# Head normalisation: column-halved PSUM sums and logarithms in `head_sums` and `head_roots`

A Trainium2 kernel in raw Bass, reviewed for correctness before it was run.

## The reference

~~~python
import jax, jax.numpy as jnp
from jax import lax
import numpy as np
D_MODEL = 1024
BATCH = 1
SEQ = 512
DEPTH = 2
N_A_LAYERS = DEPTH // 2
N_B_LAYERS = DEPTH - N_A_LAYERS
LRU_WIDTH = D_MODEL * 3 // 2
LRU_BLOCKS = 16
LRU_BLOCK_W = LRU_WIDTH // LRU_BLOCKS
CONV_WIDTH = 4
LRU_C = 8.0
N_Q_HEADS = 16
N_KV_HEADS = 2
GROUP = N_Q_HEADS // N_KV_HEADS
HEAD_DIM = 64
ATT_WIDTH = N_Q_HEADS * HEAD_DIM
WINDOW = 128
BLOCK = 128
EPS = 1e-6
def rmsnorm(x, g):
    x32 = x.astype(jnp.float32)
    y = x32 * lax.rsqrt(jnp.mean(x32 * x32, axis=-1, keepdims=True) + EPS)
    return (y * g.astype(jnp.float32)).astype(x.dtype)
def causal_depthwise_conv(u, w, b):
    r = u.shape[-1]
    out = lax.conv_general_dilated(
        u, w.astype(u.dtype)[:, None, :], window_strides=(1,),
        padding=[(CONV_WIDTH - 1, 0)],
        dimension_numbers=("NWC", "WIO", "NWC"),
        feature_group_count=r)
    return out + b.astype(u.dtype)
def _linear_combine(c1, c2):
    a1, b1 = c1
    a2, b2 = c2
    return a1 * a2, a2 * b1 + b2
def rglru_layer(x, norm_g, w_in, conv_w, conv_b, wr, br, wi, bi, lam, w_out):
    bsz, seq, _ = x.shape
    h = rmsnorm(x, norm_g)
    u = h @ w_in
    xb, gate = u[..., :LRU_WIDTH], u[..., LRU_WIDTH:]
    xb = causal_depthwise_conv(xb, conv_w, conv_b)
    xs = xb.reshape(bsz, seq, LRU_BLOCKS, LRU_BLOCK_W)
    r = jax.nn.sigmoid((jnp.einsum('bshi,hij->bshj', xs, wr).reshape(bsz, seq, LRU_WIDTH) + br).astype(jnp.float32))
    i = jax.nn.sigmoid((jnp.einsum('bshi,hij->bshj', xs, wi).reshape(bsz, seq, LRU_WIDTH) + bi).astype(jnp.float32))
    log_a = -LRU_C * r * jax.nn.softplus(-lam.astype(jnp.float32))
    a = jnp.exp(log_a)
    b = jnp.sqrt(-jnp.expm1(2.0 * log_a)) * (i * xb.astype(jnp.float32))
    _, hs = lax.associative_scan(_linear_combine, (a, b), axis=1)
    y = hs.astype(x.dtype) * jax.nn.silu(gate)
    return x + y @ w_out
def sliding_window_sink_attention(q, k, v, sinks):
    bsz, seq = q.shape[0], q.shape[1]
    nb = seq // BLOCK
    qb = q.reshape(bsz, nb, BLOCK, N_KV_HEADS, GROUP, HEAD_DIM)
    def band(t):
        cur = t.reshape(bsz, nb, BLOCK, N_KV_HEADS, HEAD_DIM)
        prev = jnp.concatenate([jnp.zeros_like(cur[:, :1]), cur[:, :-1]], axis=1)
        return jnp.concatenate([prev, cur], axis=2)
    kb, vb = band(k), band(v)
    scale = HEAD_DIM ** -0.5
    s = jnp.einsum('bnqkgd,bnskd->bnkgqs', qb, kb).astype(jnp.float32) * scale
    qi = jnp.arange(BLOCK)[:, None] + BLOCK
    kj = jnp.arange(2 * BLOCK)[None, :]
    dist = qi - kj
    abs_k = jnp.arange(nb)[:, None, None] * BLOCK - BLOCK + kj[None]
    valid = (dist >= 0)[None] & (dist < WINDOW)[None] & (abs_k >= 0)
    slopes = jnp.exp2(-8.0 * jnp.arange(1, N_Q_HEADS + 1, dtype=jnp.float32) / N_Q_HEADS)
    slopes = slopes.reshape(N_KV_HEADS, GROUP)
    alibi = -slopes[:, :, None, None] * dist.astype(jnp.float32)[None, None]
    s = jnp.where(valid[None, :, None, None], s + alibi[None, None], -jnp.inf)
    sink = sinks.astype(jnp.float32).reshape(N_KV_HEADS, GROUP)[None, None, :, :, None, None]
    m = jnp.maximum(jnp.max(s, axis=-1, keepdims=True), sink)
    p = jnp.exp(s - m)
    denom = jnp.sum(p, axis=-1, keepdims=True) + jnp.exp(sink - m)
    p = (p / denom).astype(v.dtype)
    o = jnp.einsum('bnkgqs,bnskd->bnqkgd', p, vb)
    return o.reshape(bsz, seq, ATT_WIDTH)
def swa_layer(x, k, v, norm_g, w_in, q_norm_g, sinks, w_out):
    bsz, seq, _ = x.shape
    h = rmsnorm(x, norm_g)
    u = h @ w_in
    q, gate = u[..., :ATT_WIDTH], u[..., ATT_WIDTH:]
    q = rmsnorm(q.reshape(bsz, seq, N_Q_HEADS, HEAD_DIM), q_norm_g)
    o = sliding_window_sink_attention(q, k, v, sinks)
    y = o * jax.nn.silu(gate)
    return x + y @ w_out
def first_inputs(seed: int = 0) -> dict:
    key = jax.random.key(seed)
    ks = jax.random.split(key, 20)
    nA, nB, R, D = N_A_LAYERS, N_B_LAYERS, LRU_WIDTH, D_MODEL
    f32 = jnp.float32
    nrm = lambda k, shape, s: jax.random.normal(k, shape, f32) * s
    x = jax.random.normal(ks[0], (BATCH, SEQ, D), f32)
    a_norm_g = 1.0 + nrm(ks[1], (nA, D), 0.02)
    a_w_in = nrm(ks[2], (nA, D, 2 * R), D ** -0.5)
    a_conv_w = nrm(ks[3], (nA, CONV_WIDTH, R), CONV_WIDTH ** -0.5)
    a_conv_b = nrm(ks[4], (nA, R), 0.01)
    a_gate_r_w = nrm(ks[5], (nA, LRU_BLOCKS, LRU_BLOCK_W, LRU_BLOCK_W), LRU_BLOCK_W ** -0.5)
    a_gate_r_b = nrm(ks[6], (nA, R), 0.01)
    a_gate_i_w = nrm(ks[7], (nA, LRU_BLOCKS, LRU_BLOCK_W, LRU_BLOCK_W), LRU_BLOCK_W ** -0.5)
    a_gate_i_b = nrm(ks[8], (nA, R), 0.01)
    a8 = jax.random.uniform(ks[9], (nA, R), f32, 0.9, 0.999)
    a0 = a8 ** (1.0 / LRU_C)
    a_lambda = jnp.log(a0) - jnp.log1p(-a0)
    a_w_out = nrm(ks[10], (nA, R, D), R ** -0.5)
    kv_norm_g = 1.0 + nrm(ks[11], (D,), 0.02)
    w_kv = nrm(ks[12], (D, 2 * N_KV_HEADS * HEAD_DIM), D ** -0.5)
    k_norm_g = 1.0 + nrm(ks[13], (HEAD_DIM,), 0.02)
    b_norm_g = 1.0 + nrm(ks[14], (nB, D), 0.02)
    b_w_in = nrm(ks[15], (nB, D, 2 * ATT_WIDTH), D ** -0.5)
    q_norm_g = 1.0 + nrm(ks[16], (nB, HEAD_DIM), 0.02)
    sinks = nrm(ks[17], (nB, N_Q_HEADS), 0.5)
    b_w_out = nrm(ks[18], (nB, ATT_WIDTH, D), ATT_WIDTH ** -0.5)
    return {"x": x, "a_norm_g": a_norm_g, "a_w_in": a_w_in, "a_conv_w": a_conv_w,
            "a_conv_b": a_conv_b, "a_gate_r_w": a_gate_r_w, "a_gate_r_b": a_gate_r_b,
            "a_gate_i_w": a_gate_i_w, "a_gate_i_b": a_gate_i_b, "a_lambda": a_lambda,
            "a_w_out": a_w_out, "kv_norm_g": kv_norm_g, "w_kv": w_kv, "k_norm_g": k_norm_g,
            "b_norm_g": b_norm_g, "b_w_in": b_w_in, "q_norm_g": q_norm_g, "sinks": sinks,
            "b_w_out": b_w_out}
def first_block(x, a_norm_g, a_w_in, a_conv_w, a_conv_b, a_gate_r_w, a_gate_r_b,
              a_gate_i_w, a_gate_i_b, a_lambda, a_w_out, kv_norm_g, w_kv, k_norm_g,
              b_norm_g, b_w_in, q_norm_g, sinks, b_w_out):
    bsz, seq, _ = x.shape
    k = v = None
    for layer in range(DEPTH):
        if layer < N_A_LAYERS:
            l = layer
            x = rglru_layer(x, a_norm_g[l], a_w_in[l], a_conv_w[l], a_conv_b[l],
                            a_gate_r_w[l], a_gate_r_b[l], a_gate_i_w[l], a_gate_i_b[l],
                            a_lambda[l], a_w_out[l])
            if layer == N_A_LAYERS - 1:
                kv = rmsnorm(x, kv_norm_g) @ w_kv
                kv = kv.reshape(bsz, seq, 2, N_KV_HEADS, HEAD_DIM)
                k = rmsnorm(kv[:, :, 0], k_norm_g)
                v = kv[:, :, 1]
        else:
            l = layer - N_A_LAYERS
            x = swa_layer(x, k, v, b_norm_g[l], b_w_in[l], q_norm_g[l], sinks[l], b_w_out[l])
    return x
DEPTH_2 = 1
GRID_W = 64
A_HEADS = D_MODEL // (2 * HEAD_DIM)
A_KV_HEADS = A_HEADS // 4
A_WINDOW = 128
A_BLOCK = 128
B_HEADS = D_MODEL // (2 * HEAD_DIM)
B_KH_MAX = 8
B_KW = 16
D_FF = 4 * D_MODEL
A_WIDTH = A_HEADS * HEAD_DIM
A_KV_WIDTH = A_KV_HEADS * HEAD_DIM
B_WIDTH = B_HEADS * HEAD_DIM
IN_WIDTH = A_WIDTH + 2 * A_KV_WIDTH + 3 * B_WIDTH + 2 * D_MODEL
def rms_norm(x, g):
    xf = x.astype(jnp.float32)
    var = jnp.mean(xf * xf, axis=-1, keepdims=True)
    return (xf * lax.rsqrt(var + EPS)).astype(x.dtype) * g
def alibi_slopes(n):
    return 2.0 ** (-8.0 * jnp.arange(1, n + 1, dtype=jnp.float32) / n)
def windowed_gqa(q, k, v, sink):
    b, s, _, d = q.shape
    nb = s // A_BLOCK
    grp = A_HEADS // A_KV_HEADS
    qb = q.reshape(b, nb, A_BLOCK, A_KV_HEADS, grp, d)
    pad = ((0, 0), (A_BLOCK, A_BLOCK), (0, 0), (0, 0))
    kp = jnp.pad(k, pad)
    vp = jnp.pad(v, pad)
    slopes = alibi_slopes(A_HEADS).reshape(A_KV_HEADS, grp)
    sink_f = sink.astype(jnp.float32).reshape(A_KV_HEADS, grp)
    scale = d ** -0.5
    def block(i):
        qi = qb[:, i]
        ki = lax.dynamic_slice_in_dim(kp, i * A_BLOCK, 3 * A_BLOCK, axis=1)
        vi = lax.dynamic_slice_in_dim(vp, i * A_BLOCK, 3 * A_BLOCK, axis=1)
        q_pos = i * A_BLOCK + jnp.arange(A_BLOCK)
        k_pos = (i - 1) * A_BLOCK + jnp.arange(3 * A_BLOCK)
        dist = jnp.abs(q_pos[:, None] - k_pos[None, :])
        valid = (dist <= A_WINDOW) & (k_pos[None, :] >= 0) & (k_pos[None, :] < s)
        sc = jnp.einsum('bqkgd,bskd->bkgqs', qi, ki).astype(jnp.float32) * scale
        sc = sc - slopes[:, :, None, None] * dist.astype(jnp.float32)
        sc = jnp.where(valid, sc, -jnp.inf)
        sink_col = jnp.broadcast_to(sink_f[None, :, :, None, None], sc.shape[:-1] + (1,))
        p = jax.nn.softmax(jnp.concatenate([sc, sink_col], axis=-1), axis=-1)[..., :-1]
        return jnp.einsum('bkgqs,bskd->bqkgd', p.astype(v.dtype), vi)
    out = lax.map(block, jnp.arange(nb))
    return jnp.moveaxis(out, 0, 1).reshape(b, s, A_WIDTH)
def neighborhood_attn(q, k, v, rpb):
    b, s, h, d = q.shape
    rows = s // GRID_W
    kh = min(B_KH_MAX, rows)
    qg = q.reshape(b, rows, GRID_W, h, d)
    kg = k.reshape(b, rows, GRID_W, h, d)
    vg = v.reshape(b, rows, GRID_W, h, d)
    cols = jnp.arange(GRID_W)
    col_start = jnp.clip(cols - B_KW // 2, 0, GRID_W - B_KW)
    col_idx = col_start[:, None] + jnp.arange(B_KW)[None, :]
    dc = col_idx - cols[:, None] + (B_KW - 1)
    rpb_f = rpb.astype(jnp.float32)
    scale = d ** -0.5
    def row(r):
        r0 = jnp.clip(r - kh // 2, 0, rows - kh)
        kr = lax.dynamic_slice_in_dim(kg, r0, kh, axis=1)
        vr = lax.dynamic_slice_in_dim(vg, r0, kh, axis=1)
        kn = kr[:, :, col_idx]
        vn = vr[:, :, col_idx]
        qr = lax.dynamic_index_in_dim(qg, r, axis=1, keepdims=False)
        sc = jnp.einsum('bchd,brckhd->bhcrk', qr, kn).astype(jnp.float32) * scale
        dr = r0 + jnp.arange(kh) - r + (B_KH_MAX - 1)
        bias = rpb_f[:, dr[:, None, None], dc[None, :, :]]
        sc = sc + jnp.transpose(bias, (0, 2, 1, 3))[None]
        p = jax.nn.softmax(sc.reshape(b, h, GRID_W, kh * B_KW), axis=-1)
        p = p.reshape(b, h, GRID_W, kh, B_KW).astype(v.dtype)
        return jnp.einsum('bhcrk,brckhd->bchd', p, vn)
    out = lax.map(row, jnp.arange(rows))
    return jnp.moveaxis(out, 0, 1).reshape(b, s, B_WIDTH)
def second_inputs(seed: int = 0) -> dict:
    key = jax.random.key(seed)
    ks = jax.random.split(key, 14)
    f32 = jnp.float32
    def nrm(k, shape, scale):
        return jax.random.normal(k, shape, f32) * scale
    return {
        "x": nrm(ks[0], (BATCH, SEQ, D_MODEL), 1.0),
        "norm_mix": 1.0 + nrm(ks[1], (DEPTH_2, D_MODEL), 0.02),
        "w_in": nrm(ks[2], (DEPTH_2, D_MODEL, IN_WIDTH), D_MODEL ** -0.5),
        "b_gate": nrm(ks[3], (DEPTH_2, 2 * D_MODEL), 0.01),
        "sink": nrm(ks[4], (DEPTH_2, A_HEADS), 0.5),
        "rpb": nrm(ks[5], (DEPTH_2, B_HEADS, 2 * B_KH_MAX - 1, 2 * B_KW - 1), 0.1),
        "w_proj_a": nrm(ks[6], (DEPTH_2, A_WIDTH, D_MODEL), A_WIDTH ** -0.5),
        "w_proj_b": nrm(ks[7], (DEPTH_2, B_WIDTH, D_MODEL), B_WIDTH ** -0.5),
        "w_out": nrm(ks[8], (DEPTH_2, D_MODEL, D_MODEL), D_MODEL ** -0.5),
        "norm_mlp": 1.0 + nrm(ks[9], (DEPTH_2, D_MODEL), 0.02),
        "w_up": nrm(ks[10], (DEPTH_2, D_MODEL, D_FF), D_MODEL ** -0.5),
        "w_down": nrm(ks[11], (DEPTH_2, D_FF, D_MODEL), D_FF ** -0.5),
        "norm_final": 1.0 + nrm(ks[12], (D_MODEL,), 0.02),
    }
def second_block(x, norm_mix, w_in, b_gate, sink, rpb, w_proj_a, w_proj_b, w_out,
              norm_mlp, w_up, w_down, norm_final):
    b, s, _ = x.shape
    sizes = [A_WIDTH, A_KV_WIDTH, A_KV_WIDTH, B_WIDTH, B_WIDTH, B_WIDTH, D_MODEL, D_MODEL]
    offsets = [int(o) for o in np.cumsum(sizes)[:-1]]
    for l in range(DEPTH_2):
        h = rms_norm(x, norm_mix[l])
        z = h @ w_in[l]
        q_a, k_a, v_a, q_b, k_b, v_b, g_a, g_b = jnp.split(z, offsets, axis=-1)
        y_a = windowed_gqa(q_a.reshape(b, s, A_HEADS, HEAD_DIM),
                           k_a.reshape(b, s, A_KV_HEADS, HEAD_DIM),
                           v_a.reshape(b, s, A_KV_HEADS, HEAD_DIM), sink[l])
        y_b = neighborhood_attn(q_b.reshape(b, s, B_HEADS, HEAD_DIM),
                                k_b.reshape(b, s, B_HEADS, HEAD_DIM),
                                v_b.reshape(b, s, B_HEADS, HEAD_DIM), rpb[l])
        gates = jax.nn.sigmoid((jnp.concatenate([g_a, g_b], axis=-1) + b_gate[l])
                               .astype(jnp.float32)).astype(x.dtype)
        merged = (gates[..., :D_MODEL] * (y_a @ w_proj_a[l])
                  + gates[..., D_MODEL:] * (y_b @ w_proj_b[l]))
        x = x + merged @ w_out[l]
        h2 = rms_norm(x, norm_mlp[l])
        x = x + jnp.square(jax.nn.relu(h2 @ w_up[l])) @ w_down[l]
    return rms_norm(x, norm_final)
def setup_inputs(seed=0):
    out = dict(first_inputs(seed))
    for name, value in second_inputs(seed + 1).items():
        if name != "x":
            out[name + "_2"] = value
    return out
def reference(
    x, a_norm_g, a_w_in, a_conv_w, a_conv_b, a_gate_r_w, a_gate_r_b, a_gate_i_w, a_gate_i_b,
    a_lambda, a_w_out, kv_norm_g, w_kv, k_norm_g, b_norm_g, b_w_in, q_norm_g, sinks, b_w_out,
    norm_mix_2, w_in_2, b_gate_2, sink_2, rpb_2, w_proj_a_2, w_proj_b_2, w_out_2, norm_mlp_2,
    w_up_2, w_down_2, norm_final_2,
):
    x = first_block(
        x, a_norm_g, a_w_in, a_conv_w, a_conv_b, a_gate_r_w, a_gate_r_b, a_gate_i_w, a_gate_i_b,
        a_lambda, a_w_out, kv_norm_g, w_kv, k_norm_g, b_norm_g, b_w_in, q_norm_g, sinks,
        b_w_out,
    )
    return second_block(
        x, norm_mix_2, w_in_2, b_gate_2, sink_2, rpb_2, w_proj_a_2, w_proj_b_2, w_out_2,
        norm_mlp_2, w_up_2, w_down_2, norm_final_2,
    )
_drawn_inputs = setup_inputs
def setup_inputs(seed=0):
    import zlib
    import numpy as np
    out = dict(_drawn_inputs(seed))
    spreads = {}
    factors = {'a_norm_g': 5.0,
     'a_gate_r_b': 8.0,
     'a_gate_i_b': 8.0,
     'kv_norm_g': 8.0,
     'k_norm_g': 8.0,
     'b_norm_g': 8.0,
     'q_norm_g': 8.0,
     'sinks': 27.527,
     'norm_mix_2': 8.0,
     'b_gate_2': 200.0,
     'sink_2': 8.0,
     'rpb_2': 43.338,
     'norm_mlp_2': 25.368,
     'norm_final_2': 22.863}
    for name, (base, spread) in spreads.items():
        noise = np.random.default_rng([zlib.crc32(name.encode()), seed]).standard_normal(out[name].shape)
        drawn = base * np.exp(spread * noise) if base else spread * noise
        out[name] = __import__('jax').numpy.asarray(drawn.astype(out[name].dtype))
    for name, factor in factors.items():
        out[name] = (out[name] * factor).astype(out[name].dtype)
    return out
~~~

## The kernel before

This version passed the check below.

Parts that the change does not touch are left out, as marked.

~~~python
import concourse.bass as bass
from concourse import mybir
from contextlib import ExitStack
import numpy as np
F = mybir.dt.float32
R = mybir.dt.float32r
ACT = mybir.ActivationFunctionType
ALU = mybir.AluOpType
S = 512
D = 1024
KD = 8
LW = 1536
NBLK = 4
UT = 8
NRAW = 3
NHL = 4
KH = 4
ROUNDS = 4
BIG = 1.0e30
LOG_AND_EXP = "natural_log_exp_and_others"
EXP_AND_TANH = "exp_and_others"
BW = 96
PIECE = [slice(32 * m, 32 * m + 32) for m in range(3)]
# ... lines 24 to 30 left out
CHANNELS = channel_order()
PAR = {}
PAR_N = 0
# ... lines 34 to 37 left out
CST = {}
CST_N = 0
# ... lines 40 to 46 left out
PARTS = ("P1", "P1", "P5", "P5", "P6", "P6", "P3", "P3", "P7", "P7", "P2", "P2", "P4", "P4")
REGION = {"P1": (0, 1), "P6": (0, 1), "P7": (0, 1), "P4": (0, 1), "P5": (2, 3), "P3": (2, 3), "P2": (4, 5)}
OPENS = ("P1", "P5", "P2")
FORM = {"P1": 0, "P4": 1, "P2": 2, "P5": 3, "P7": 4, "P6": 5, "P3": 6}
ADDS_TO = {"P1": "11", "P5": "22", "P6": "12", "P3": "12", "P7": "22", "P2": "11", "P4": "21"}
PLACE = {"11": (2, 0), "12": (2, 1), "21": (0, 0), "22": (0, 1)}
# ... lines 53 to 232 left out
def build(nc, xT, wst, wcr, par, cst, nbias, msk, wdn, fin, out):
    ctx = ExitStack()
    with ctx:
        def sem(n):
            return ctx.enter_context(nc.semaphore(n))
        def sb(n, shape, dt=F, c=ctx):
            return c.enter_context(nc.sbuf_tensor(n, shape, dt))
# ... lines 240 to 273 left out
        bank = [ctx.enter_context(nc.psum_tensor(f"ps{i}", [128, 512], F))[:, :] for i in range(8)]
# ... lines 275 to 313 left out
        ybl = sb("ybl", [128, 4, S], R, ph)
        gu_c = [sb("gu3", [128, S], F, ph)[:, :], sq[1]]
        th_c = [sb(f"th3{i}", [128, S], F, ph)[:, :] for i in range(2)]
        qa = sb("qa", [128, 4, S], F, ma)
# ... lines 318 to 351 left out
        warm_done, tile_done, nb_done = (sem(n) for n in ("warm_done", "tile_done", "nb_done"))
        hsum_done, swap_in = sem("hsum_done"), sem("swap_in")
        sums_in, hq_done, hl_done, nh_done, nl_done = (sem(n) for n in ("sums_in", "hq_done", "hl_done", "nh_done", "nl_done"))
        vturn_done, score_done, turn_done, prod_done = (sem(n) for n in ("vturn_done", "score_done", "turn_done", "prod_done"))
        hi_done, xh_done, kvh_done, sq_done, ln_done, rstd_done = (
            sem(n) for n in ("hi_done", "xh_done", "kvh_done", "sq_done", "ln_done", "rstd_done"))
        exp_lam, ci_done, xsh_done, th_done, gate_read, a_done, t_done, c_done, yh_done = (
            sem(n) for n in ("exp_lam", "ci_done", "xsh_done", "th_done", "gate_read", "a_done", "t_done",
                             "c_done", "yh_done"))
        hln_done, hrq_done, v_done, exp_done, es1_done, pta_done, o_done = (
            sem(n) for n in ("hln_done", "hrq_done", "v_done", "exp_done", "es1_done", "pta_done", "o_done"))
        rstd8_done, y2h_done, gt_done, mh_done, fsq_done, fh_done = (
            sem(n) for n in ("rstd8_done", "y2h_done", "gt_done", "mh_done", "fsq_done", "fh_done"))
# ... lines 365 to 381 left out
        def P_(n, i=None, j=None):
# ... lines 383 to 385 left out
            return part[:, a + i:a + (i + 1 if j is None else j)]
        def C_(n, i=None):
            a, b = CST[n]
            return cstt[:, a:b] if i is None else cstt[:, a + i:a + i + 1]
        def drvc(a, b):
            return drv[:, a:b]
        ident = C_("ident")
        lo, hi = slice(0, 64), slice(64, 128)
        x_part = [0, 1, 2, 2, 3, 3, 4, 4]
        def x_at(k):
            return 80 + S * k
        first_parts = [slice(0, 384), slice(384, 1024)]
        def blk(n):
            return slice(n * 128, n * 128 + 128)
        A_X = end["silu", 11] + 1
        A_END = end["wa", 7] + 1
        B_X = end["bq", 15] + 1
        B_END = end["wb", 7] + 1
        C_X = end["z", 33] + 1
        C_END = end["wc", 7] + 1
        STARTS = [0, A_END, B_END, C_END]
        DRV_ALL = 8
        UP_AT = [ch.units[form_no[r, "P1", 0] - 2 * KH][1] for r in range(ROUNDS)]
        DN_END = [end["dn", r, "P4", 1] + 1 for r in range(ROUNDS)]
# ... lines 410 to 420 left out
        V_NO = {("v1",): 1, ("va",): 2, ("vt", 0): 3, ("vt", 1): 4, ("vt", 2): 5, ("vt", 3): 6}
# ... lines 422 to 453 left out
        def unit_split(q, v):
            q.wait_ge(hi_done, v + 2)
            q.wait_ge(lo_done, v + 2)
        D1, D2 = C_("D1"), C_("D2")
        jobs, t_no, u_no, pack_no = [], 0, 0, 0
        copies, copied, bank_read = {"act": 0, "dve": 0}, {}, {}
# ... lines 460 to 469 left out
        for c in range(4):
            for half in range(2):
                jobs.append(dict(kind="n", c=c, half=half, k0=0, nk=2))
        for m, job in enumerate(jobs):
            first = {"s": 0, "w": 16, "n": 24}[job["kind"]]
            job["no"], job["first"], job["t0"] = m, first, t_no
# ... lines 476 to 490 left out
        ONE_TURN = ("s", "n")
        SIDE = (*range(10, 16), *range(24, 32))
        PAIRED = ('s', 'n')
        SETS = {"s": (0, 16, A_END + 44.5, 0.84), "w": (16, 24, B_END + 52.3, 1.28), "n": (24, 32, B_END + 145.3, 1.6)}
# ... lines 495 to 533 left out
            return ring[x % len(ring)], len(ring)
        def stat_(m, which, a, b):
            return stat[:, which, 4 * (m % 2) + a:4 * (m % 2) + b]
        def grid_block(ap, i):
            if i < 3:
                return ap.rearrange("p (r c) -> p r c", r=8)[:, :, 8 + 16 * i:24 + 16 * i]
            return ap.rearrange("p (r s c) -> p r s c", r=8, s=8)[:, :, 0:8:7, :]
        def grid_inner(ap):
            return ap.rearrange("p (r c) -> p r c", r=8)[:, :, 8:56].rearrange("p r (b c) -> p b r c", b=3)
        def grid_keys(ap):
            return ap.rearrange("p (r b c) -> p b r c", r=8, b=4)
        def key_block(i, kb):
            return (i + kb) if i < 3 else 3 * kb
        def keys(job):
            return slice(job["k0"] * 128, (job["k0"] + job["nk"]) * 128)
        NORM_AT = [22.0, A_END + 13.2, B_END + 9.8, C_END + 9.8, 4000.0]
        SPLIT, LOW_BY_VECTOR = 9, 5
        X_AT = [-8.0, -3.2, 1.0, 1.5, 8.0, 8.5, 9.0, 9.5]
        SQ_AT = [-2.0, -1.0, 6.0, 7.0, 10.0, 11.0, 12.0, 13.0]
        UNIT_AT = {1: 4.0, 2: 8.7, 3: 16.0, 4: 23.0}
        LOW_AFTER = {u: 1.6 for u in range(1, 5)}
        LOW_AFTER[2] = 0.5
        for u in range(5, 32):
            UNIT_AT[u] = ch.units[u][1] - (15.0, 18.0, 17.0, 17.0, 17.0, 23.0, 18.0, 15.0, 18.0, 17.0, 15.0, 15.0, 21.0, 17.0, 13.0, 15.0, 13.0, 15.0, 13.0, 13.0, 15.0, 15.0, 17.0, 18.0, 15.0, 15.0, 15.0)[u - 5]
            LOW_AFTER[u] = 2.25
        for u in range(len(UNIT_AT) + 1, n_units):
            if u < form_no[0, "P1", 0]:
                UNIT_AT[u] = max(ch.units[u][1] - 20.0, UNIT_AT[u - 1] + 5.0)
            else:
                late = {("P5", 1): 3.2, ("P4", 1): -1.5}.get(ch.units[u][0][2:], 0.0)
                UNIT_AT[u] = max(ch.units[u - NHL][2] + 2.0 + late, UNIT_AT[u - 1] + 3.2)
        UNIT_AT[48] += 1.5
        for u, late in enumerate((0.0, 0.0, 0.0, 0.0, 0.0, 0.0, 0.0, 0.0, 0.0, 0.0, 0.0, 0.0, 0.0, 0.0, 0.0, -1.5, -4.5, 0.0, 3.0, 3.0, 0.0, -4.5, -4.5, 0.0, 4.5, 4.5)):
            UNIT_AT[32 + u] += late
        HEAD_CHUNKS = [("kv", 0), ("bq", 0), ("bq", 1), ("bq", 2), ("bq", 3), ("bq", 4), ("bq", 5), ("bq", 6), ("bq", 7)]
        HEAD_U = [qu[0]] + [q1[:, c, :] for c in range(8)]
        def head_tick(i):
            return ev_at[HEAD_CHUNKS[i]]
        def sum_tick(i):
            return head_tick(i) + (5.2 if i == 0 else 3.6 if i == 4 else 4.6 if i < LOW_BY_VECTOR else 7.0)
        def head_bank(i):
            return bank[2 if i > 4 else TB[1] if i % 2 else PV]
        SUMS = {1: "wa", 2: "wb", 3: "wc"}
        def gate_tick(c):
            return end["gi", c] + (2.2, 4.2, 7.2)[c % 3]
        def root_tick(g):
            return gate_tick(3 * g + 2) + (5.5, 5.5, 4.0, 1.5)[g]
        def scan_tick(c):
            g, m = c // 3, c % 3
            return ev_at["silu", c + 3] + (0.3, 0.3, 0.3)[m] if g < 3 else root_tick(g) + 3.5 + 3.5 * m
        def y_tick(c):
            done = [step_at["prod", m, jobs[m]["nk"] - 1] for m in (7, 15)]
            return max(ev_at["bq", 8 + c] + 2.4, done[c // 4] + 1.4 + (1.1 if c > 3 else 6.0) * (c % 4))
        FINAL = ROUNDS - 1
        def row_done(q, n, half):
            p = {(1, 1): "P3", (1, 0): "P2", (0, 1): "P7", (0, 0): "P4"}[n // 2, half]
            q.wait_ge(ev_done, ev_no(("dn", FINAL, p, n % 2)))
        def row_tick(n, half):
            if half:
                return ev_at["dn", FINAL, "P3" if n > 1 else "P7", 1] + 1.2
            return ev_at["dn", FINAL, "P2" if n > 1 else "P4", n % 2] + 1.0
        def x_turned(q):
            q.wait_ge(xturn_done, 4)
            q.wait_ge(xl_done, 32)
            q.wait_ge(xh_done, 32)
            q.wait_ge(sq_done, 41)
        block = ctx.enter_context(nc.Block())
        @block.sync
        def _(e):
            q = Stream(e)
            def weights():
                for w in range(wst.shape[0]):
                    if w == 0:
                        yield -75
                        e.dma_start(raw_t[:, 0, first_parts[0]], wst[0, :, first_parts[0]]).then_inc(raw_first, 16)
                        continue
                    yield (-64, -60)[w - 1] if w < NRAW else ch.units[ring[w]][1] - 40.0
                    if w >= NRAW:
                        unit_split(q, ring[w - NRAW])
                    e.dma_start(raw_t[:, w % NRAW, :], wst[w, :, :]).then_inc(raw_in[w % NRAW], 16)
            def downs():
                for r in range(ROUNDS):
                    for n, (b, quarter, kk) in enumerate([(b11, 11, 0), (b12, 12, 0), (b11, 11, 1), (b12, 12, 1),
                                                          (b22, 22, 0), (b22, 22, 1), (b21, 21, 0), (b21, 21, 1)]):
                        yield UP_AT[r] + 6.0 + 5.0 * n
# ... lines 619 to 625 left out
            def gains():
                yield UP_AT[1] + 3.0
                q.wait_ge(sum_done, 28)
                for h in range(2):
                    e.dma_start(sq[h], fin[:, 512 * h:512 * h + 512]).then_inc(fin_in, 16)
            def starts():
                yield -72
# ... lines 633 to 676 left out
            def stores():
                yield 5000
                for i, n in enumerate((2, 3, 0)):
                    q.wait_ge(out_dve, i + 1)
                    q.wait_ge(out_pool, i + 1)
# ... lines 682 to 687 left out
        def _(e):
# ... lines 689 to 697 left out
            def gates_cross(g):
                q.wait_ge(cross_in[g % 2], 16 * (g // 2 + 1))
                q.wait_ge(piece_done, 3 * g + 3)
                for n, kind in enumerate(("gr", "gi")):
                    for to in range(3):
                        done = e.matmul(bank[ch.bank[kind, 3 * g + to]][PIECE[to]], crossw[0:BW, g % 2, n, to, :], pieces[0:BW, :],
                                        start=False, stop=False, skip_group_check=True)
                done.then_inc(tile_done, 1)
            def moving(name, k):
# ... lines 707 to 740 left out
            def down_tile(name, k, high, low, stop):
# ... lines 742 to 747 left out
                on = p not in OPENS
                e.matmul(o, a, high, start=(k == 0 and not on), stop=False, skip_group_check=on)
                e.matmul(o, a, low, start=False, stop=False, skip_group_check=on)
                e.matmul(o, b, high, start=False, stop=stop, skip_group_check=on).then_inc(tile_done, 1)
            def gemm():
                for t, (name, k, stop) in enumerate(ch.tiles):
                    yield float(t)
                    u, s = ch.unit_of[t]
# ... lines 756 to 767 left out
                    if name[0] == "dn":
                        if k == 0 and name[1] == 0:
                            q.wait_ge(xtok_done, 4)
                            q.wait_ge(xd_done, 4)
                        half = slice(512 * (k % 2), 512 * (k % 2) + 512)
                        down_tile(name, k, wh_t[:, u % NHL, half], wl_t[:, u % NHL, half], stop)
                        continue
# ... lines 775 to 777 left out
                    if t == 0:
                        q.wait_ge(xh_done, 1)
                        e.matmul(o, high, xgh[:, 0, :], start=True, stop=False)
                        e.matmul(o, low, xgh[:, 0, :], start=False, stop=False)
                        q.wait_ge(xl_done, 1)
                        e.matmul(o, high, xgl[:, 0, :], start=False, stop=False).then_inc(tile_done, 1)
                        continue
                    a, b = moving(name, k)
                    e.matmul(o, high, a, start=(k == 0), stop=False)
                    e.matmul(o, high, b, start=False, stop=False)
                    done = e.matmul(o, low, a, start=False, stop=stop)
                    if t in ch.at_cross:
                        gates_cross(ch.at_cross[t])
                    else:
                        done.then_inc(tile_done, 1)
            def norm(s, tick):
# ... lines 794 to 796 left out
                    q.wait_ge(odd_done, 4)
                else:
                    q.wait_ge(nh_done, s)
                    q.wait_ge(nl_done, s)
                    q.wait_ge(sums_in, 1)
                q.wait_ge(rstd_done, s)
                if s == 2:
                    q.wait_ge(o_done, 8)
                if s == 3:
                    q.wait_ge(ol_done, 8)
                if s:
                    e.matmul(bank[NB], sums_r[0], sqh[0], start=True, stop=False)
                    e.matmul(bank[NB], sums_r[0], sql[0], start=False, stop=True).then_inc(nb_done, 1)
                else:
                    e.matmul(bank[NB], C_("ones"), rstd, start=True, stop=True).then_inc(nb_done, 1)
            def turn_x():
                for s in range(2):
                    yield UP_AT[0] + (16.5, 26.5)[s]
                    q.wait_ge(ev_done, ev_no(("wc", 7)))
                    q.wait_ge(xtok_done, 2 * s)
                    q.wait_ge(xd_done, 2 * s)
                    for n in (s, 2 + s):
                        for j in range(KD):
                            done = e.transpose(bank[2 * (n // 2) + j // 4][:, blk(j % 4)], xt[:, j, blk(n)], ident)
                        done.then_inc(xturn_done, 1)
            def warm_up():
                yield -60
                q.wait_ge(zero_in, 1)
                for _ in range(5):
                    done = e.matmul(bank[6][:, 0:256], ssq[:, 0:128], ssq[:, 0:256], start=True, stop=True)
                done.then_inc(warm_done, 1)
            def head_sums():
                for i in range(9):
                    yield sum_tick(i)
                    q.wait_ge(sq_done, 16 + i + 1)
                    q.wait_ge(cst2_in, 16)
                    q.wait_ge(rstd_done, 2)
                    q.wait_ge(ev_done, ev_no(("wa", 7)))
                    if i != 5:
                        q.wait_ge(qn_done, i if i > 5 else i - 1)
                    q.wait_ge(hl_done, i + 1)
                    q.wait_ge(sums_in, 2)
                    e.matmul(head_bank(i), sums_r[1], sqh[i % 2], start=True, stop=False)
                    e.matmul(head_bank(i), sums_r[1], sql[i % 2], start=False, stop=True).then_inc(hsum_done, 1)
            def turn_v(name, src, tick, o):
                yield tick
                q.wait_ge(ev_done, ev_no(name))
                if name[0] == "kv":
                    q.wait_ge(qn_done, 5)
                if name[1] >= 14 and name[0] == "z":
                    wait_bank(q, ("vt", name[1] - 14))
                for n in range(NBLK):
                    done = e.transpose(o[:, blk(n)], src[:, blk(n)], ident)
                done.then_inc(vturn_done, 1)
            def scores(kind):
                for m in range(*SETS[kind][:2]):
                    job = jobs[m]
                    for i in (0, 2):
                        yield step_at["score", m, i]
                        x = 4 * m + i
                        if m in SIDE:
                            q.wait_ge(bias_done, 4 * (m - 1) if m - 1 in SIDE else 4 * m)
                            if m % 2:
                                side_free(m)
                        else:
                            q.wait_ge(bias_done, x if kind == "w" else 4 * m)
                        a = 2 * job["half"] + i // 2
                        for p, r in ((0, lo), (1, hi)):
                            if kind == "s":
                                g = job["g"]
                                q.wait_ge(qn_done, 3 + 4 * g + 2 * job["half"])
                                q.wait_ge(ke_done, 2)
                                q.wait_ge(swap_in, 32)
                                own, seen = q1[r, 4 * g + a, blk(job["n"])], ke[g][r, keys(job)]
                            elif kind == "w":
                                q.wait_ge(ev_done, ev_no(("z", 3)))
                                q.wait_ge(ka_done, 2)
                                q.wait_ge(swap_in, 64)
                                own, seen = qa[r, a, blk(job["n"])], kea[r, job["g"], keys(job)]
                            else:
                                c = job["c"]
                                q.wait_ge(ev_done, ev_no(("z", 10 + c)))
                                q.wait_ge(qb_done, c + 1)
                                q.wait_ge(ev_done, ev_no(("z", 6 + c)))
                                own = qb[r, c, blk(a)]
                                if a < 3:
                                    seen = kb_t[r, c, 128 * a:128 * a + 256]
                                else:
                                    seen = kb_t[r, c, :].rearrange("p (b t) -> p b t", b=4)[:, 0:4:3, :]
                            e.matmul(score_place(m, i + p), own, seen, start=True, stop=True).then_inc(score_done, 1)
            def side_free(m):
                if jobs[m]["kind"] == "s":
# ... lines 889 to 955 left out
        def _(e):
# ... lines 957 to 962 left out
            def weights_high():
# ... lines 964 to 966 left out
                e.activation(wh_t[:, 0, first_parts[1]], raw_t[:, 0, first_parts[1]], ACT.Copy).then_inc(hi_done, 1)
                for v, (kind, _, _) in enumerate(ch.units):
                    if v == 0:
                        continue
# ... lines 971 to 993 left out
            def norm(s):
# ... lines 995 to 997 left out
                if s:
                    q.wait_ge(ev_done, ev_no([("silu", 11), ("bq", 15), ("z", 33)][s - 1]))
                e.activation(rstd, bank[NB], ACT.Ln, bias=C_("eps", 0)).then_inc(ln_done, 1)
                q.wait_ge(ln_done, s + 1)
                e.activation(rstd, rstd, ACT.Exp, scale=-0.5).then_inc(rstd_done, 1)
# ... lines 1003 to 1009 left out
            def row_norms():
                for i, n in enumerate((2, 3, 0, 1)):
                    yield row_tick(n, 1)
                    row_done(q, n, 1)
# ... lines 1014 to 1016 left out
                    q.wait_ge(half_sum, i + 1)
                    e.activation(stat[:, 1, n:n + 1], stat[:, 0, n:n + 1], ACT.Identity, scale=1.0 / D, bias=C_("eps", 0)).then_inc(half_var, 1)
                for i, n in enumerate((2, 3, 0, 1)):
                    yield row_tick(n, 0)
                    row_done(q, n, 0)
# ... lines 1022 to 1025 left out
                    q.wait_ge(half_var, i + 1)
                    e.activation(stat[:, 3, n:n + 1], stat[:, 2, n:n + 1], ACT.Ln, scale=1.0 / D, bias=stat[:, 1, n:n + 1]).then_inc(row_ln, 1)
                    q.wait_ge(row_ln, i + 1)
                    e.activation(stat[:, 3, 4 + n:5 + n], stat[:, 3, n:n + 1], ACT.Exp, scale=-0.5).then_inc(row_rstd, 1)
# ... lines 1030 to 1033 left out
            def conv(c):
# ... lines 1035 to 1037 left out
                e.activation(xs[c % 6], ub[c % 2][:, 3:3 + S], ACT.Identity, scale=P_("cw", 36 + c),
                             bias=P_("cb", c)).then_inc(ci_done, 1)
                yield ev_at["conv", c] + 7.0
                q.wait_ge(conv_done[c % 2], 3 * (c // 2) + 3)
# ... lines 1042 to 1049 left out
            def gate(c):
# ... lines 1051 to 1054 left out
                q.wait_ge(t_done, c)
                e.activation(trr, bank[ch.bank["gr", c]], ACT.Tanh, scale=0.5, bias=drvc(HBR + c, HBR + c + 1)).then_inc(gate_read, 1)
                q.wait_ge(tile_done, end["gi", c] + 1)
                q.wait_ge(ix_done, c - 2)
                e.activation(tii[c % 3], bank[ch.bank["gi", c]], ACT.Tanh, scale=0.5,
                             bias=drvc(HBI + c, HBI + c + 1)).then_inc(gate_read, 1)
                yield gate_tick(c) + 1.5
                q.wait_ge(gate_read, 2 * c + 1)
                q.wait_ge(scan_done, c - 2)
                e.activation(aa[c % 3], trr, ACT.Exp, scale=drvc(NL4 + c, NL4 + c + 1), bias=drvc(NL4 + c, NL4 + c + 1)).then_inc(a_done, 1)
                q.wait_ge(yh_done, c - 2)
                q.wait_ge(yl_done, c - 2)
                e.activation(cc[c % 3], trr, ACT.Tanh, scale=drvc(PL2 + c, PL2 + c + 1), bias=drvc(PL2 + c, PL2 + c + 1)).then_inc(t_done, 1)
            def roots(g):
                yield root_tick(g)
# ... lines 1070 to 1076 left out
            def splits(s, j):
# ... lines 1078 to 1083 left out
                    e.activation(y2h[:, j, :], xt[:, j, :], ACT.Copy, scale=P_("kv_g", j)).then_inc(kvh_done, 1)
                q.wait_ge(tile_done, (0, A_X, B_X, C_X)[s])
                e.activation(xgh[:, j, :], xt[:, j, :], ACT.Copy, scale=P_(("", "b_g", "mix_g", "mlp_g")[s], j)).then_inc(xh_done, 1)
                n = n0 + j
                if s == 1 and j == 1:
                    q.wait_ge(odd_done, 3)
                elif s == 2 and j < 2:
                    q.wait_ge(hrq_done, 8 + j)
                else:
                    q.wait_ge(sum_done, max(4, 4 + 8 * (s - 1) + j - 1) if j >= 2 or s == 1 else 8 * s - 5 + j)
                if s == 3:
                    q.wait_ge(mb_done, 8)
                e.activation(sq[n % 2], xt[:, j, :], ACT.Square).then_inc(sq_done, 1)
                if j == 6:
                    e.preload_act_table_set(LOG_AND_EXP)
            def piece(c):
                g, m = c // 3, c % 3
                yield ev_at["conv", c] + 18.0
                q.wait_ge(conv_done[c % 2], 3 * (c // 2) + 3)
                if g:
                    q.wait_ge(tile_done, end["gi", 3 * g - 1] + 1)
                e.activation(pieces[PIECE[m], :], xs[c % 6][PIECE[m]], ACT.Copy).then_inc(piece_done, 1)
            def head_squares():
                for i in range(9):
                    yield head_tick(i) + 0.8
                    q.wait_ge(ev_done, ev_no(HEAD_CHUNKS[i]))
                    if i < 2:
                        q.wait_ge(sum_done, 11 + i)
                    else:
                        q.wait_ge(hrq_done, i - 1)
                    e.activation(sqh[i % 2], HEAD_U[i], ACT.Square).then_inc(sq_done, 1)
            def sums_high():
                yield 60.0
                q.wait_ge(cst_in, 16)
                q.wait_ge(cst2_in, 16)
                for o, n in zip(sums_r, ("ones", "hones")):
                    e.activation(o, C_(n), ACT.Copy).then_inc(sums_in, 1)
            def norm_high(s):
                yield NORM_AT[s] - 2.2
                q.wait_ge(sum_done, 4 + 8 * s)
                q.wait_ge(tile_done, (A_END, B_END, C_END)[s - 1])
                if s > 1:
                    q.wait_ge(hsum_done, 9)
                if s > 2:
                    q.wait_ge(prod_done, jobs[31]["t0"] + 2)
                e.activation(sqh[0], ssq, ACT.Copy).then_inc(nh_done, 1)
            def head_roots():
                for i in range(9):
                    yield sum_tick(i) + 1.2
                    q.wait_ge(hsum_done, i + 1)
                    e.activation(sq[i % 2], head_bank(i), ACT.Ln, bias=C_("eps", 0)).then_inc(hln_done, 1)
                    q.wait_ge(hln_done, i + 1)
                    e.activation(head_bank(i), sq[i % 2], ACT.Exp, scale=-0.5).then_inc(hrq_done, 1)
                yield sum_tick(8) + 1.3
                e.preload_act_table_set(EXP_AND_TANH)
            def copy_v(n, dst, src, tick):
                yield tick
                q.wait_ge(vturn_done, n)
                q.wait_ge(tile_done, A_END if n == 1 else B_END)
                e.activation(dst, src.rearrange("p (n c) -> p n c", n=NBLK), ACT.Copy).then_inc(v_done, 1)
            def silu_b(c):
                yield ev_at["bq", 8 + c] + 1.1
                q.wait_ge(ev_done, ev_no(("bq", 8 + c)))
                q.wait_ge(silu2_done, c - 1)
                e.activation(th_b[c % 2], gu_b[c % 2], ACT.Tanh, scale=0.5).then_inc(th_done, 1)
            def y_high(c):
                yield y_tick(c) + 0.6
                q.wait_ge(y2_done, c + 1)
                q.wait_ge(tile_done, end["kv", 1] + 1)
                e.activation(y2h[:, c, :], sgt[:, c, :], ACT.Copy).then_inc(y2h_done, 1)
            def exps(kind):
                for m in range(*SETS[kind][:2]):
                    w = 128 * jobs[m]["nk"]
                    for i in range(4):
                        yield score_tick(m, i) + 0.8
                        x = 4 * m + i
                        q.wait_ge(bias_done, x + 1)
                        if m >= 2:
                            q.wait_ge(rd_done, 2 * m - 2)
                        pa = p_tile(m, i)[0][:, 0:w]
                        e.activation(pa, pa, ACT.Exp, scale=-1.0, bias=stat_(m, 0, i, i + 1),
                                     accum_out=stat_(m, 1, i, i + 1)).then_inc(exp_done, 1)
                        if i % 2 and kind != "n":
                            yield score_tick(m, i) + 0.8
                            q.wait_ge(es0_done, 2 * m + i // 2 + 1)
                            es = stat_(m, 2, i - 1, i + 1)
                            e.activation(es, es, ACT.Exp).then_inc(es1_done, 1)
            def turn_copies(kind):
                for m in range(*SETS[kind][:2]):
                    for kb in range(jobs[m]["nk"]):
                        t = jobs[m]["t0"] + kb
                        if copied[m, kb][0] == "act":
                            packed = jobs[m]["packed"]
                            yield step_at["turn", m, 0 if packed else kb] + 1.8
# ... lines 1178 to 1200 left out
            def gates_c():
                for m in range(16):
# ... lines 1203 to 1206 left out
                    else:
                        q.wait_ge(ev_done, ev_no(("pa", m - 2) if m < 10 else ("pb", m - 10)))
                    e.activation(th_c[m % 2], gu_c[m % 2], ACT.Tanh, scale=0.5, bias=drvc(HBG + m, HBG + m + 1)).then_inc(gt_done, 1)
            def merged_high():
                for j in range(KD):
# ... lines 1212 to 1255 left out
        def _(e):
            q = Stream(e)
            def weights_low():
# ... lines 1259 to 1261 left out
                for i in range(2):
                    yield (-8.5, -3.5)[i]
                    q.wait_ge(hi_done, i + 1)
                    e.tensor_tensor(wl_t[:, 0, first_parts[i]], raw_t[:, 0, first_parts[i]],
                                    f32(wh_t[:, 0, first_parts[i]]), ALU.subtract).then_inc(lo_done, 1)
                for v, (kind, _, _) in enumerate(ch.units):
                    if v == 0:
                        continue
# ... lines 1270 to 1327 left out
            def first_sums():
                for n, k in enumerate((3, 5, 7)):
                    yield SQ_AT[k] + 1.3
                    q.wait_ge(sq_done, k + 1)
# ... lines 1332 to 1337 left out
            def derive():
# ... lines 1339 to 1351 left out
                q.wait_ge(cst_in, 16)
                e.tensor_scalar(drvc(GQ8, GQ8 + 8), C_("qs1"), P_("gq"), None, ALU.mult, ALU.bypass).then_inc(drv_done, 1)
                q.wait_ge(exp_lam, 1)
                e.tensor_scalar(z_, e_, 2.0, None, ALU.add, ALU.bypass).then_inc(drv_done, 1)
# ... lines 1356 to 1363 left out
                e.tensor_scalar(s_, z2, 1.0 / 15.0, None, ALU.mult, ALU.bypass).then_inc(drv_done, 1)
                for n, c in enumerate((13, 11, 9, 7, 5, 3)):
                    q.wait_ge(drv_done, 13 + n)
                    e.scalar_tensor_tensor(s_, s_, 1.0 / c, z2, ALU.add, ALU.mult).then_inc(drv_done, 1)
# ... lines 1368 to 1446 left out
            def norm_low(s):
                yield NORM_AT[s] - 1.2
                q.wait_ge(nh_done, s)
                q.wait_ge(tile_done, (A_END, B_END, C_END)[s - 1])
                e.tensor_tensor(sql[0], ssq, f32(sqh[0]), ALU.subtract).then_inc(nl_done, 1)
            def head_low(i):
                yield head_tick(i) + 1.2
# ... lines 1454 to 1456 left out
                else:
                    q.wait_ge(hrq_done, i - 1)
                e.tensor_tensor(sq[i % 2], HEAD_U[i], HEAD_U[i], ALU.mult).then_inc(hq_done, 1)
                yield head_tick(i) + 1.8
                q.wait_ge(sq_done, 16 + i + 1)
                q.wait_ge(hq_done, i + 1)
                e.tensor_tensor(sql[i % 2], sq[i % 2], f32(sqh[i % 2]), ALU.subtract).then_inc(hl_done, 1)
            def head_norm():
                for i in range(9):
# ... lines 1466 to 1468 left out
                    col = P_("gk") if i == 0 else drvc(GQ8 + i - 1, GQ8 + i)
                    e.scalar_tensor_tensor(HEAD_U[i], HEAD_U[i], col, head_bank(i), ALU.mult, ALU.mult).then_inc(qn_done, 1)
            def key_copies():
                yield head_tick(0) + 9.3
# ... lines 1473 to 1594 left out
            def query_a():
                for c in range(4):
                    name = ("z", c)
                    yield ev_at[name]
                    q.wait_ge(tile_done, end[name] + 1)
                    e.scalar_tensor_tensor(qa[:, c, :], bank[ch.bank[name]], C_("qs2", c), rstd, ALU.mult, ALU.mult).then_inc(ev_done, 1)
            def key_b(c):
                name = ("z", 10 + c)
# ... lines 1603 to 1725 left out
            def row_outs():
                for i, n in enumerate((2, 3, 0, 1)):
# ... lines 1728 to 1730 left out
                    x_ = xtok[:, n, 0:512]
                    e.scalar_tensor_tensor(x_, x_, stat[:, 3, 4 + n:5 + n], sq[0], ALU.mult, ALU.mult).then_inc(out_dve, 1)
            lanes = [zeros(), weights_low(), weight_sums_here(), first_low(), first_sums(), derive(), heads(), head_norm(), key_copies(), value(), key_a(),
                     value_a(), query_a(), out_lows(), gates_c(), merge_a(), merge_b(), merged_low(), row_outs()]
# ... lines 1735 to 1746 left out
        def _(e):
# ... lines 1748 to 1762 left out
            def sums(s):
                n0, t0 = (0, 8, 25, 33)[s], (0, 4, 12, 20)[s]
                for j in range(KD):
                    yield ev_at[SUMS[s], j] + 1.6
                    q.wait_ge(sq_done, n0 + j + 1)
                    if j == 0:
                        q.wait_ge(nb_done, s)
                        e.tensor_scalar(ssq, sq[(n0 + j) % 2], 1.0, 1.0, ALU.mult, ALU.mult).then_inc(sum_done, 1)
                    else:
                        q.wait_ge(sum_done, t0 + j)
                        e.tensor_tensor(ssq, ssq, sq[(n0 + j) % 2], ALU.add).then_inc(sum_done, 1)
            def head_low(i):
                yield head_tick(i) + 1.2
                q.wait_ge(ev_done, ev_no(HEAD_CHUNKS[i]))
                q.wait_ge(hrq_done, i - 1)
                e.tensor_tensor(sq[i % 2], HEAD_U[i], HEAD_U[i], ALU.mult).then_inc(hq_done, 1)
                yield head_tick(i) + 2.5
                q.wait_ge(sq_done, 16 + i + 1)
                q.wait_ge(hq_done, i + 1)
                e.tensor_tensor(sql[i % 2], sq[i % 2], f32(sqh[i % 2]), ALU.subtract).then_inc(hl_done, 1)
            def packs(kind):
                for m in range(*SETS[kind][:2]):
# ... lines 1785 to 1815 left out
            def row_gains():
                for i, n in enumerate((2, 3, 0, 1)):
                    yield row_tick(n, 1) + 3.0 + 0.1 * i
                    q.wait_ge(half_sum, i + 1)
                    q.wait_ge(fin_in, 32)
                    e.tensor_tensor(xtok[:, n, 512:1024], xtok[:, n, 512:1024], sq[1], ALU.mult).then_inc(gain_done, 1)
                for i, n in enumerate((2, 3, 0)):
                    yield row_tick(n, 0) + 3.0
# ... lines 1824 to 1974 left out
def kernel(**inputs):
# ... lines 1976 to 1991 left out
    aps = [nc.dram_tensor(n, v.shape, F, kind="ExternalInput").ap() for n, v in arrays.items()]
    o = nc.dram_tensor("outT", (128, S // 128, D), F, kind="ExternalOutput").ap()
# ... lines 1994 to 1998 left out
~~~

## The change

The nine head norms (one key chunk and eight query chunks) sum squares on TensorE and take the reciprocal root on ScalarE as Ln then Exp. The change cuts each 512-column sum into two halves of 256 columns, each with its own high and low matmul and its own `hsum_done` increment. ScalarE can then take the logarithm of the first half while TensorE is still summing the second, which shortens the chain sum, Ln, Exp. Semaphore targets are rescaled to two increments per chunk, and the Exp still covers the full width.

~~~diff
--- before.py
+++ after.py
@@ -572,8 +572,9 @@
         def sum_tick(i):
             return head_tick(i) + (5.2 if i == 0 else 3.6 if i == 4 else 4.6 if i < LOW_BY_VECTOR else 7.0)
         def head_bank(i):
             return bank[2 if i > 4 else TB[1] if i % 2 else PV]
+        HALVES = [slice(0, 256), slice(256, 512)]
         SUMS = {1: "wa", 2: "wb", 3: "wc"}
         def gate_tick(c):
             return end["gi", c] + (2.2, 4.2, 7.2)[c % 3]
         def root_tick(g):
@@ -835,10 +836,11 @@
                     if i != 5:
                         q.wait_ge(qn_done, i if i > 5 else i - 1)
                     q.wait_ge(hl_done, i + 1)
                     q.wait_ge(sums_in, 2)
-                    e.matmul(head_bank(i), sums_r[1], sqh[i % 2], start=True, stop=False)
-                    e.matmul(head_bank(i), sums_r[1], sql[i % 2], start=False, stop=True).then_inc(hsum_done, 1)
+                    for t in HALVES:
+                        e.matmul(head_bank(i)[:, t], sums_r[1], sqh[i % 2][:, t], start=True, stop=False)
+                        e.matmul(head_bank(i)[:, t], sums_r[1], sql[i % 2][:, t], start=False, stop=True).then_inc(hsum_done, 1)
             def turn_v(name, src, tick, o):
                 yield tick
                 q.wait_ge(ev_done, ev_no(name))
                 if name[0] == "kv":
@@ -1122,18 +1124,19 @@
                 yield NORM_AT[s] - 2.2
                 q.wait_ge(sum_done, 4 + 8 * s)
                 q.wait_ge(tile_done, (A_END, B_END, C_END)[s - 1])
                 if s > 1:
-                    q.wait_ge(hsum_done, 9)
+                    q.wait_ge(hsum_done, 18)
                 if s > 2:
                     q.wait_ge(prod_done, jobs[31]["t0"] + 2)
                 e.activation(sqh[0], ssq, ACT.Copy).then_inc(nh_done, 1)
             def head_roots():
                 for i in range(9):
                     yield sum_tick(i) + 1.2
-                    q.wait_ge(hsum_done, i + 1)
-                    e.activation(sq[i % 2], head_bank(i), ACT.Ln, bias=C_("eps", 0)).then_inc(hln_done, 1)
-                    q.wait_ge(hln_done, i + 1)
+                    for h, t in enumerate(HALVES):
+                        q.wait_ge(hsum_done, 2 * i + h + 1)
+                        e.activation(sq[i % 2][:, t], head_bank(i)[:, t], ACT.Ln, bias=C_("eps", 0)).then_inc(hln_done, 1)
+                    q.wait_ge(hln_done, 2 * i + 2)
                     e.activation(head_bank(i), sq[i % 2], ACT.Exp, scale=-0.5).then_inc(hrq_done, 1)
                 yield sum_tick(8) + 1.3
                 e.preload_act_table_set(EXP_AND_TANH)
             def copy_v(n, dst, src, tick):
~~~

## The check

The check is the build for the chip, then a run in the instruction-level simulator with its race detector on. The run must end, and the outputs must be finite and agree with the reference within bounds. The ways it can end:

A. it passes
B. a data race: two accesses to the same memory (SBUF, PSUM or DRAM) that nothing orders, a PSUM bank conflict among them
C. a semaphore race: a wait that different increments can meet, or an increment or clear that is not ordered with a wait and can change what the wait sees
D. deadlock or hang: instructions wait on each other for ever, whether the build finds the cycle, the simulator stops, or the run times out
E. NaN or inf turns up in an output or on the way
F. wrong values: finite, but they differ from the reference by more than the check allows
G. a read of memory that was never written or still holds another tile's data, or an access out of bounds
H. the build refuses the kernel: no space, an operand or instruction that the hardware rules do not allow, or a check of the builder such as low-precision accumulation
I. the chip stops the program with an error

## The review, before the run

**PSUM bank shared by both halves (least trusted).** `head_bank(i)` returns one whole bank: `bank[2 if i > 4 else TB[1] if i % 2 else PV]`. Each bank is `[128, 512]` fp32, so a row is exactly 2 KiB. `HALVES` therefore cuts columns inside one bank, over the same 128 partitions.

For chunk `i`, TensorE issues four matmuls in a row:
- high and low on columns 0:256, with the low one raising `hsum_done` to 2i+1;
- high and low on columns 256:512, with the low one raising it to 2i+2.

No wait stands between the halves. ScalarE does `q.wait_ge(hsum_done, 2 * i + h + 1)`. For h=0 it is released at 2i+1 and reads `head_bank(i)[:, 0:256]`. At that moment TensorE starts writing `head_bank(i)[:, 256:512]`.

Nothing orders that read against the two second-half matmuls. ScalarE waits only for the earlier increment, and TensorE waits for no `hln_done`. The bytes are disjoint, but the bank and all four quadrants are the same. The Trainium skill's PSUM page says that TensorE writing and ScalarE reading one bank × quadrant collide even at disjoint columns, and that semaphores must guard by bank.

The window is real. Two 256-column matmuls take at least 2 × 256 / 2.4 ≈ 213 ns warm, about twice that cold, and the Ln of 256 columns takes roughly as long. The yield values only place instructions in each engine's program order; they are not waits. All nine trips have this pattern, starting with the key chunk. The old code waited for the single increment after the last matmul, so it had no such overlap.

**Counts.** `hsum_done` now rises 2 × 9 = 18 times, all from TensorE in program order. The trip waits are 2i+1 and 2i+2, the last being 18, and `norm_high` was moved from 9 to 18. `hln_done` rises 18 times and the Exp waits for 2i+2. No shown wait on either semaphore keeps an old number. Some lines are left out, but `head_squares`, both `head_low` bodies and the shown part of `head_sums` use `hrq_done`, `hl_done` or `qn_done`, whose counts are unchanged.

**Deadlock.** No new wait runs from ScalarE back to TensorE. `hrq_done` and `qn_done` still rise once per chunk. Safe.

**Written bits and accumulation.** The second half's `start=True` clears the bits of the whole bank, not the data. The first group has already closed with `stop=True`, and nothing accumulates onto columns 0:256 afterwards. Safe for the values. `turn_v` already packs four transposes into one bank.

**`sq`, `sqh`, `sql` reuse.** Ln writes `sq[i % 2]` only after the first half's matmuls. These come after `hl_done` reached i+1, so the subtraction that read `sq` is finished. `sqh` and `sql` are rewritten only after `hrq_done` i-1. That Exp follows both Lns and hence all four matmuls of chunk i-2. Safe.

**Exp in place.** Exp writes the full bank after `hln_done` 2i+2. That implies `hsum_done` 2i+2, so TensorE is finished there. `head_norm` multiplies by the bank, and the next user of the bank waits on `qn_done`; neither changes. Safe.

**Shapes and dtypes.** Slices are 256 wide on moving operand, output and `sq`. The stationary `sums_r[1]` is unchanged and the fp32r operands are the same tiles. `HALVES` is defined before the closures run. Each column sees the same two products in the same order, so the numerics are the same.

The remaining doubt is whether the detector judges PSUM by bank or only by bytes. A by-byte test would let this through, with correct values.

Chances: A 12%, B 80%, C 2%, D 1%, E 1%, F 1%, G 1%, H 1%, I 1%.

Forecast: B.

## The result

The version failed with a data race.

~~~text
PsumBankConflict: PSUM bank conflict (core 0): Activation READ(ps7) and the earlier PE WRITE(ps7) both use PSUM bank 7, partitions 0-31, and nothing orders them: the earlier instruction is PE instruction #1035 and engine Activation is only synchronized with PE instructions through #1033. Two engines may not access one 2048-byte PSUM bank within the same 32-partition quadrant at the same time, reads included and whether or not their bytes overlap (here partitions 0-127 on PE and 0-127 on Activation): the bank is one single-ported RAM per partition and the hardware does not arbitrate. On trn2 the NEFF runs to completion and NRT reports TRAINIUM_NC_ERROR_TYPE_PSUM_COLLISION (NRT_EXEC_COMPLETED_WITH_ERR, code 1004), a colliding read can return corrupted data and a colliding Activation or DVE write is mostly dropped; measured for every pairing of a PE write, an Activation read or write and a DVE read or write in one block, clean across quadrants and across banks. Order the two with a semaphore wait, or put them on different banks. (neuron-cc's scheduler fences such pairs, in a pass concourse does not run; Tile serializes the accesses to each PSUM bank.)
Prior Instruction I-1860 :  PE Matmult out=[dt.float32@ps7_set+256:[[512, 128], [1, 256]]] in=[dt.float32r@sql0_set+256:[[512, 128], [1, 256]], dt.float32r@hones_r_set:[[128, 128], [1, 128]]] start_tensor_calc=False stop_tensor_calc=True tile_size=(128, 128) tile_position=(0, 0)  update:S[hsum_done]++1
Current Instruction I-6936 : ACT Activation wait:S[hsum_done]>=1 out=[dt.float32@sq0_set:[[512, 128], [1, 256]]] in=[dt.float32@ps7_set:[[512, 128], [1, 256]], dt.float32@cstt_set+140:[[1037, 128], [1, 1]], 1, 0] func=ActivationFunctionType.Ln  update:S[hln_done]++1
~~~

## The repair

A later version passed the same check. Against the failing version:

~~~diff
--- before.py
+++ after.py
@@ -1126,22 +1126,21 @@
                 q.wait_ge(tile_done, (A_END, B_END, C_END)[s - 1])
                 if s > 1:
                     q.wait_ge(hsum_done, 18)
                 if s > 2:
                     q.wait_ge(prod_done, jobs[31]["t0"] + 2)
                 e.activation(sqh[0], ssq, ACT.Copy).then_inc(nh_done, 1)
             def head_roots():
                 for i in range(9):
                     yield sum_tick(i) + 1.2
-                    for h, t in enumerate(HALVES):
-                        q.wait_ge(hsum_done, 2 * i + h + 1)
-                        e.activation(sq[i % 2][:, t], head_bank(i)[:, t], ACT.Ln, bias=C_("eps", 0)).then_inc(hln_done, 1)
-                    q.wait_ge(hln_done, 2 * i + 2)
+                    q.wait_ge(hsum_done, 2 * i + 2)
+                    e.activation(sq[i % 2], head_bank(i), ACT.Ln, bias=C_("eps", 0)).then_inc(hln_done, 1)
+                    q.wait_ge(hln_done, i + 1)
                     e.activation(head_bank(i), sq[i % 2], ACT.Exp, scale=-0.5).then_inc(hrq_done, 1)
                 yield sum_tick(8) + 1.3
                 e.preload_act_table_set(EXP_AND_TANH)
             def copy_v(n, dst, src, tick):
                 yield tick
                 q.wait_ge(vturn_done, n)
                 q.wait_ge(tile_done, A_END if n == 1 else B_END)
                 e.activation(dst, src.rearrange("p (n c) -> p n c", n=NBLK), ACT.Copy).then_inc(v_done, 1)
             def silu_b(c):
~~~

## Why

**The fault.** A chunk's two half sums lie in one PSUM bank, and ScalarE was let into that bank after the first of them. `head_bank(i)` returns one whole `[128, 512]` fp32 tile, which is 2 KiB per partition and so one bank. `HALVES` cuts its columns, so both halves keep the same bank and the same 128 partitions.

In `head_sums` the engine issues four matmuls per trip with no wait between them:
1. high, columns 0:256;
2. low, columns 0:256, raising `hsum_done` to 2i+1;
3. high, columns 256:512;
4. low, columns 256:512, raising `hsum_done` to 2i+2.

In `head_roots` the first Ln runs behind `q.wait_ge(hsum_done, 2 * i + h + 1)` with h=0. That covers matmuls 1 and 2 only. Nothing orders matmuls 3 and 4 against that Ln, in either direction.

**Matching the message.** The reported Activation has `wait:S[hsum_done]>=1`. Since 2·i + h + 1 = 1 only for i=0 and h=0, it is the first Ln of the first trip. It reads columns 0:256 of `ps7` and writes `sq0_set`.

The tool says Activation is synchronised with PE only through #1033, while the conflicting write is #1035. The first increment meets `>=1`, so #1033 is matmul 2 of trip 0, and two places later stands matmul 4. The printed fields agree: output `ps7_set+256`, input `sql0_set+256`, `stop_tensor_calc=True`, and an update of `hsum_done`. The bytes do not overlap; the message says that this does not matter within one bank and quadrant.

**The repair.** The line that cures the fault is `q.wait_ge(hsum_done, 2 * i + 2)` ahead of a single Ln over the full bank. That value is reached only when matmul 4 has completed. The increment sits on the matmul itself, and TensorE finishes matmuls in order, so no sum of the chunk is still being written when ScalarE reads. This is real ordering and does not merely quiet the checker.

Going back to one Ln per trip is not what removes the conflict. Two half-width Lns, both behind 2i+2, would be ordered just as well (not run).

`q.wait_ge(hln_done, i + 1)` follows from having one Ln per trip. With nine increments in all, the old target of 2 on trip 0 would wait for a second increment that the same engine issues only after that wait.

The split matmuls, `HALVES` and `q.wait_ge(hsum_done, 18)` in `norm_high` all stay. They passed the later check, so neither the split nor the rescaled count was at fault. The intended overlap is gone.

**Not settled.** The message shows one pair, from trip 0. By the code all nine trips share the pattern, but no run shows the others. Putting the two halves in different banks might keep the overlap; that was not run, and whether a bank is free at those times is not established.

## On a chip

It could do harm on a chip: the Trainium skill's PSUM page reports that a TensorE write and a ScalarE read in one bank and quadrant raise `PSUM_COLLISION` (status 1004) even at disjoint columns, with colliding reads mostly returning wrong data. The tool's message gives the same status and says that a colliding read can return corrupted data. Whether these two accesses would meet in the same cycles is not shown, since the ordering is missing but the timing on silicon was not measured here.

## The review in hindsight

The forecast was right, and so was the cause. The deciding step was to take `head_bank(i)` as one full 2 KiB bank and then set the h=0 wait of 2i+1 against the two matmuls issued after that increment: "TensorE waits for no `hln_done`." The doubt it kept, whether the detector judges by bank or by byte, was settled by the message in favour of the bank.

One estimate was loose. The review puts the two matmuls at 213 ns or more warm and about twice that cold, and says that the Ln of 256 columns "takes roughly as long". By the ScalarE figures for an activation with a per-partition bias operand, it is about 280 + 0.833 × 256 ≈ 493 ns, nearer the cold figure than the warm one; 213 ns is only the per-element part. The verdict did not depend on this, since the missing order alone is the fault, and none of these figures shows when within those spans the bank is read or written on silicon.

## What to carry to other kernels

When a PSUM result is split so that one engine can start on the first part while TensorE fills the second, check that the parts lie in different banks or different 32-partition quadrants; disjoint columns of one bank are not enough. For each read of PSUM, list every matmul into that bank (and every access to it by another engine, since those pairs collide too), and check that the wait covers the last one issued or that the later ones wait for the read. Correct semaphore totals do not prove this: here all the counts were consistent and the early target still let the reader in two matmuls too soon.
